# A change to a kernel

A Trainium2 kernel in Tile. Each change is traced through the code before it is run; then its result is given, and at the end why.

## The inputs

From the reference program:

~~~python
D_MODEL = 1024
BATCH = 1
SEQ = 512
DEPTH = 2
N_MIXERS = 3
MEM_LEN = 256
DA_HEADS = 8
DA_HEAD_DIM = 64
DA_QBLOCK = 128
ROPE_THETA = 10000.0
POOL_WINDOWS = (2, 4, 8, 16)
POOL_GROUPS = len(POOL_WINDOWS)
POOL_GROUP_DIM = D_MODEL // POOL_GROUPS
RET_HEADS = 4
RET_QK_DIM = D_MODEL // RET_HEADS
RET_V_DIM = 2 * RET_QK_DIM
RET_CHUNK = 128
XA_HEADS = 4
XA_HEAD_DIM = D_MODEL // XA_HEADS
D_FF = 2816
DEEPNORM_ALPHA = (2 * DEPTH) ** 0.25
DEEPNORM_BETA = (8 * DEPTH) ** -0.25
LN_EPS = 1e-5
N_DA = len(range(0, DEPTH, N_MIXERS))
N_POOL = len(range(1, DEPTH, N_MIXERS))
N_RET = len(range(2, DEPTH, N_MIXERS))
kernel_name = "hybrid_diffattn_pool_retention_deepnorm"
_drawn_inputs = setup_inputs
def setup_inputs(seed: int = 0) -> dict:
    key = jax.random.key(seed)
    ks = jax.random.split(key, 24)
    f32 = jnp.float32
    D, F = D_MODEL, D_FF
    nrm = lambda k, shape, std: jax.random.normal(k, shape, f32) * std
    x = nrm(ks[0], (BATCH, SEQ, D), 1.0)
    mem = nrm(ks[1], (BATCH, MEM_LEN, D), 1.0)
    offset = jax.random.randint(ks[2], (BATCH, 1), 0, 4096, dtype=jnp.int32)
    positions = (jnp.arange(SEQ, dtype=jnp.int32)[None, :] + offset).astype(jnp.int32)
    ffn_w_in = nrm(ks[3], (DEPTH, 2, D, 2 * F), D ** -0.5)
    ffn_w_out = nrm(ks[4], (DEPTH, 2, F, D), F ** -0.5 * DEEPNORM_BETA)
    ln_g = 1.0 + nrm(ks[5], (DEPTH, 4, D), 0.02)
    ln_b = nrm(ks[6], (DEPTH, 4, D), 0.02)
    da_w_qkv = nrm(ks[7], (N_DA, D, 3 * DA_HEADS * 2 * DA_HEAD_DIM), D ** -0.5)
    da_w_o = nrm(ks[8], (N_DA, DA_HEADS * 2 * DA_HEAD_DIM, D),
                 (DA_HEADS * 2 * DA_HEAD_DIM) ** -0.5 * DEEPNORM_BETA)
    da_lam_q = nrm(ks[9], (N_DA, 2, DA_HEAD_DIM), 0.1)
    da_lam_k = nrm(ks[10], (N_DA, 2, DA_HEAD_DIM), 0.1)
    da_subln_g = 1.0 + nrm(ks[11], (N_DA, 2 * DA_HEAD_DIM), 0.02)
    pool_w = nrm(ks[12], (N_POOL, POOL_GROUPS, POOL_GROUP_DIM, POOL_GROUP_DIM),
                 POOL_GROUP_DIM ** -0.5 * DEEPNORM_BETA)
    pool_b = nrm(ks[13], (N_POOL, POOL_GROUPS, POOL_GROUP_DIM), 0.02)
    pool_scale = 1.0 + nrm(ks[14], (N_POOL, D), 0.02)
    ret_w_qkvg = nrm(ks[15], (N_RET, D, 2 * RET_HEADS * RET_QK_DIM + 2 * RET_HEADS * RET_V_DIM),
                     D ** -0.5)
    ret_w_o = nrm(ks[16], (N_RET, RET_HEADS * RET_V_DIM, D),
                  (RET_HEADS * RET_V_DIM) ** -0.5 * DEEPNORM_BETA)
    xa_wq = nrm(ks[17], (DEPTH, D, D), D ** -0.5)
    xa_wkv = nrm(ks[18], (DEPTH, D, 2 * D), D ** -0.5)
    xa_wo = nrm(ks[19], (DEPTH, D, D), D ** -0.5 * DEEPNORM_BETA)
    return {"x": x, "mem": mem, "positions": positions,
            "ffn_w_in": ffn_w_in, "ffn_w_out": ffn_w_out, "ln_g": ln_g, "ln_b": ln_b,
            "da_w_qkv": da_w_qkv, "da_w_o": da_w_o, "da_lam_q": da_lam_q,
            "da_lam_k": da_lam_k, "da_subln_g": da_subln_g,
            "pool_w": pool_w, "pool_b": pool_b, "pool_scale": pool_scale,
            "ret_w_qkvg": ret_w_qkvg, "ret_w_o": ret_w_o,
            "xa_wq": xa_wq, "xa_wkv": xa_wkv, "xa_wo": xa_wo}
def setup_inputs(seed=0):
    import zlib
    import numpy as np
    out = dict(_drawn_inputs(seed))
    spreads = {}
    factors = {'da_lam_q': 8.0, 'da_subln_g': 23.537, 'pool_b': 4.029, 'pool_scale': 25.197}
    for name, (base, spread) in spreads.items():
        noise = np.random.default_rng([zlib.crc32(name.encode()), seed]).standard_normal(out[name].shape)
        drawn = base * np.exp(spread * noise) if base else spread * noise
        out[name] = __import__('jax').numpy.asarray(drawn.astype(out[name].dtype))
    for name, factor in factors.items():
        out[name] = (out[name] * factor).astype(out[name].dtype)
    return out
~~~

## The kernel

This version passes the check below.

~~~python
import math
from contextlib import ExitStack, contextmanager
import numpy as np
import concourse.bass as bass
import concourse.tile as tile
from concourse import mybir
F32 = mybir.dt.float32
F32R = mybir.dt.float32r
I32 = mybir.dt.int32
AF = mybir.ActivationFunctionType
ALU = mybir.AluOpType
AX = mybir.AxisListType
PSUM = bass.MemoryType.PSUM
P = 128
D = 1024
S = 512
NT = S // P
KC = D // P
DFF = 2816
FC = DFF // P
DEPTH = 2
MEM = 256
ALPHA = (2 * DEPTH) ** 0.25
EPS = 1e-5
DA_H = 8
DA_DK = 64
XA_H = 4
WINDOWS = (2, 4, 8, 16)
LAM_INIT = 0.8 - 0.6 * math.exp(-0.3 * 0)
NEG = -float(2.0**100)
BAND = P + 16
FFN_PARTS = (8, 6, 8)
GATES = {"ffn": (1, 2, 4, 4), "xa": (1, 2)}
INV_FREQ_BITS = (
    0x3F800000, 0x3F3FF911, 0x3F0FF59A, 0x3ED7E89B, 0x3EA1E89B, 0x3E72D423, 0x3E361887, 0x3E088D77,
    0x3DCCCCCD, 0x3D99940D, 0x3D6655C2, 0x3D2CBA15, 0x3D0186E3, 0x3CC2434F, 0x3C91AD39, 0x3C5A7BF2,
    0x3C23D70A, 0x3BF5B9B0, 0x3BB8449C, 0x3B8A2E77, 0x3B4F3E38, 0x3B1B690D, 0x3AE91528, 0x3AAEC98E,
    0x3A83126F, 0x3A44948C, 0x3A136A16, 0x39DD1725, 0x39A5CB60, 0x3978A815, 0x393A7753, 0x390BD472,
)
def _two_pi_pieces():
    two_pi = 2.0 * math.pi
    pieces, rest = [], two_pi
    for bits in (11, 11, 11):
        e = math.floor(math.log2(abs(rest)))
        unit = 2.0 ** (e - bits + 1)
        c = math.floor(rest / unit) * unit
        pieces.append(c)
        rest -= c
    pieces.append(rest)
    return pieces
def shape_constants():
    p = np.arange(P)
    ident = np.eye(P, dtype=np.float32)
    mask = np.where(p[None, :] > p[:, None], np.float32(NEG), np.float32(0.0)).astype(np.float32)
    quarter, half, e = (p // 32) % 2, (p // 16) % 2, p % 16
    inv = np.array(INV_FREQ_BITS, dtype=np.uint32).view(np.float32)
    rope = np.stack([inv[quarter * 16 + e], np.where(half == 0, -1.0, 1.0)], axis=1).astype(np.float32)
    band = np.zeros((P, 4, 2, BAND), np.float32)
    t = np.arange(BAND)
    for g, w in enumerate(WINDOWS):
        for first in (0, 1):
            cnt = np.minimum(t + 1, w) if first else np.full(BAND, w)
            inside = (t[None, :] >= p[:, None]) & (t[None, :] - p[:, None] < w)
            band[:, g, first, :] = inside * (np.float32(1.0) / cnt.astype(np.float32))[None, :]
            band[:, g, first, :P] -= ident
    return {"ident": ident, "mask": mask, "rope": rope, "band": band}
WAIT = object()
def drain(units):
    for _ in units:
        pass
class Trunk:
    def __init__(self, tc, a, out, upto=8):
        self.tc, self.nc, self.a, self.out, self.upto = tc, tc.nc, a, out, upto
        self.side, self.late, self.gates = [], [], []
    def split(self, hi, lo, src):
        return (
            self.nc.scalar.copy(hi, src),
            self.nc.vector.tensor_sub(lo, src, hi.bitcast(F32)),
        )
    def split_scaled(self, hi, lo, src, scale):
        self.nc.scalar.activation(hi, src, AF.Copy, scale=scale)
        self.nc.vector.scalar_tensor_tensor(
            lo, src, scale, hi.bitcast(F32), ALU.mult, ALU.subtract
        )
    def act(self, tag, shape=(P, S), dtype=F32R):
        return self.phase.tile(list(shape), dtype, tag=tag, name=tag, bufs=self.bufs[tag])
    def pair(self, tag, shape=(P, S)):
        return self.act(tag, shape), self.act(tag, shape)
    @contextmanager
    def phase_pool(self, gain, spare, **bufs):
        self.gain, self.spare = gain, spare
        with self.tc.tile_pool(name="phase", bufs=1, reuse_waits="tile") as p:
            self.phase, self.bufs = p, bufs
            yield
    def mm(self, name):
        return self.mmp.tile([P, S], F32, tag="mm", name=name)
    def aux(self, name):
        return self.auxp.tile([P, S], F32, tag="aux", name=name)
    def small(self, tag, shape=(P, 2)):
        return self.smallp.tile(list(shape), F32, tag=tag, name=tag)
    def tmp(self, tag, shape=(P, S)):
        return self.act(tag, shape, F32)
    def mm3(self, out, w, x, start, stop):
        mm = self.nc.tensor.matmul
        mm(out, w[0], x[0], start=start, stop=False)
        mm(out, w[0], x[1], start=False, stop=False)
        mm(out, w[1], x[0], start=False, stop=stop)
        return 3 * max(107, out.shape[-1] * 0.42)
    def weave(self, main, side, gap):
        self.clock, credit = 0, 0
        for ns in main:
            self.clock += ns
            credit += ns
            while credit >= gap:
                credit = 0 if next(side, WAIT) is WAIT else credit - gap
        self.clock = float("inf")
        drain(side)
    def raw(self, shape, src):
        t = self.rawp.tile([P] + list(shape), F32, tag="raw", name="raw")
        self.nc.sync.dma_start(t, src)
        return t
    def raw_cols(self, w, c0, width=256):
        raw = self.rawp.tile([P, 8, 256], F32, tag="raw", name="raw")
        self.nc.sync.dma_start(
            raw[:, :, :width], w[:, c0 : c0 + width].rearrange("(k p) n -> p k n", p=P)
        )
        return raw
    def split_weights(self, hi, lo, src):
        if not self.gates:
            return self.split(hi, lo, src)
        gate = self.gates.pop(0)
        act, dve = self.turned if gate == NT and not self.late else self.ends[min(gate, NT - 1)]
        with self.tc.issue_after(act.ins):
            self.nc.scalar.copy(hi, src)
        with self.tc.issue_after(dve.ins):
            self.nc.vector.tensor_sub(lo, src, hi.bitcast(F32))
    def hl(self, shape):
        return (
            self.wp.tile(shape, F32R, tag="wh", name="wh"),
            self.wp.tile(shape, F32R, tag="wl", name="wl"),
        )
    def cols(self, raw, j):
        w = self.hl([P, 8, P])
        self.split_weights(w[0], w[1], raw[:, :, j * P : (j + 1) * P])
        return w
    def cols_rope(self, raw, j):
        nc = self.nc
        w = self.hl([P, 8, P])
        for m in range(2):
            o = slice(m * 64, m * 64 + 64)
            i = slice(j * P + m * 64, j * P + m * 64 + 64)
            src = raw[:, :, i].rearrange("p k (h q e) -> p k q h e", h=2, q=2)
            hi = w[0][:, :, o].rearrange("p k (q h e) -> p k q h e", q=2, h=2)
            lo = w[1][:, :, o].rearrange("p k (q h e) -> p k q h e", q=2, h=2)
            nc.scalar.copy(hi, src)
            for q in range(2):
                nc.vector.tensor_sub(lo[:, :, q], src[:, :, q], hi[:, :, q].bitcast(F32))
        return w
    def wide(self, raw):
        got = []
        for j in range(0, 8, 4):
            t = self.hl([P, 4, 256])
            self.split_weights(t[0], t[1], raw[:, j : j + 4])
            got += [(t[0][:, i], t[1][:, i]) for i in range(4)]
        return got
    def rows(self, w, k0, kn, c0):
        got = []
        for k in range(0, kn, 4):
            n = min(4, kn - k)
            raw = self.rawp.tile([P, 4, S], F32, tag="raw", name="raw")
            r0 = (k0 + k) * P
            self.nc.sync.dma_start(
                raw[:, :n], w[r0 : r0 + n * P, c0 : c0 + S].rearrange("(k p) n -> p k n", p=P)
            )
            for j in range(0, n, 2):
                t = self.hl([P, 2, S])
                self.split_weights(t[0], t[1], raw[:, j : j + 2])
                got += [(t[0][:, i], t[1][:, i]) for i in range(2)]
        return got
    def xs(self, k, t0=0, t1=S):
        h, j = divmod(k, 4)
        return self.xh[h][:, j, t0:t1], self.xl[h][:, j, t0:t1]
    def project(self, out, w, parts=((0, S),)):
        for t0, t1 in parts:
            for k in range(KC):
                yield self.mm3(
                    out[:, t0:t1],
                    (w[0][:, k], w[1][:, k]),
                    self.xs(k, t0, t1),
                    start=k == 0,
                    stop=k == KC - 1,
                )
    def load_row(self, row):
        got = [self.tmp(self.gain) for _ in range(2)]
        for half, t in enumerate(got):
            src = row[None, half * S : (half + 1) * S]
            self.nc.sync.dma_start(t, src.to_broadcast([P, S]))
        return got
    def begin_ln(self, layer, i, scale):
        self.ln_scale = scale
        self.ln_gb = [self.load_row(self.a[n][layer, i]) for n in ("ln_g", "ln_b")]
        self.ends = []
        self.ln_next = ("pool" if layer else "da", "xa", "ffn", "ffn")[i]
        self.ln_sums = [
            self.smallp.tile([P, 2], F32, tag=f"sums{t}", name="sums") for t in range(NT)
        ]
        self.last_ln = layer * 4 + i + 1 == self.upto
        self.make_xt = not self.last_ln and not (layer == 1 and i == 0)
        if self.make_xt:
            self.new_xt()
    def ln_add(self, t, half, scale, ps):
        X = self.X[t][:, half * S : (half + 1) * S]
        self.nc.vector.scalar_tensor_tensor(
            X, X, scale, ps, ALU.mult, ALU.add, accum_out=self.ln_sums[t][:, half : half + 1]
        )
    def ln_token(self, t):
        nc, X = self.nc, self.X[t]
        g, b = self.ln_gb
        s = self.ln_sums[t]
        mean, var, rstd = (self.small(n, (P, 1)) for n in ("mean", "var", "rstd"))
        nc.vector.tensor_scalar(mean, s[:, 0:1], s[:, 1:2], -1.0 / D, ALU.add, ALU.mult)
        sq = self.act(self.spare, (P, D), mybir.dt.bfloat16)
        square = nc.scalar.activation(sq, X, AF.Square, bias=mean, accum_out=var)
        nc.gpsimd.tensor_scalar(var, var, 1.0 / D, EPS * self.ln_scale**2, ALU.mult, ALU.add)
        nc.gpsimd.tensor_tensor(rstd, var, self.mhalf[:, 0:1], ALU.pow)
        for half in range(2):
            c = slice(half * S, (half + 1) * S)
            nc.vector.scalar_tensor_tensor(
                X[:, c], X[:, c], mean, g[half], ALU.add, ALU.mult
            )
            end = nc.vector.scalar_tensor_tensor(
                X[:, c], X[:, c], rstd, b[half], ALU.mult, ALU.add
            )
            if self.last_ln:
                nc.sync.dma_start(self.out[t * P : (t + 1) * P, c], X[:, c])
        self.ends.append((square, end))
        if t == NT - 1:
            self.gates = list(GATES.get(self.ln_next, ()))
        if self.make_xt:
            self.late.append(t)
    def turn_late(self, wait=0):
        while self.late[wait:]:
            t = self.late.pop(0)
            for half in range(2):
                self.turn(t, half)
    def new_xt(self):
        self.xh = [self.xtp.tile([P, 4, S], F32R, tag="xh", name="xh") for _ in range(2)]
        self.xl = [self.xtp.tile([P, 4, S], F32R, tag="xl", name="xl") for _ in range(2)]
    def turn(self, t, half, two_pass=None):
        pt = self.aux("pt").rearrange("p (c n) -> p c n", c=4)
        c0 = half * S
        self.transpose4(pt, [self.X[t][:, c0 + j * P : c0 + (j + 1) * P] for j in range(4)])
        o = slice(t * P, (t + 1) * P)
        self.turned = self.split(self.xh[half][:, :, o], self.xl[half][:, :, o], pt)
    def transpose4(self, pt, blocks):
        for j, b in enumerate(blocks):
            self.nc.tensor.transpose(pt[:, j], b, self.ident)
    def to_tokens(self, parts, w, k0, kn, first, last, scale):
        nc = self.nc
        order = [(half, t) for half in range(2) for t in range(NT)]
        ws = [None, None]
        if last and kn == 4:
            order.sort(key=lambda x: x[1])
        for half, t in order:
            c, o = slice(half * S, (half + 1) * S), slice(t * P, (t + 1) * P)
            if t == 0:
                ws[half] = self.rows(w, k0, kn, half * S)
            ps = self.mm("ps")
            for k in range(kn):
                h = parts[k]
                yield self.mm3(ps, (h[0][:, o], h[1][:, o]), ws[half][k], k == 0, k == kn - 1)
            if last:
                self.ln_add(t, half, scale if first else 1.0, ps)
                if half == 1:
                    if t < NT - 1:
                        self.turn_late()
                    self.ln_token(t)
            else:
                X = self.X[t][:, c]
                nc.vector.scalar_tensor_tensor(
                    X, X, scale if first else 1.0, ps, ALU.mult, ALU.add
                )
    def ffn(self, layer, j, ln):
        nc = self.nc
        w_in, w_out = self.a["ffn_w_in"][layer, j], self.a["ffn_w_out"][layer, j]
        c = 0
        for n, width in enumerate(FFN_PARTS):
            k0, hs = c, []
            for c in range(k0, k0 + width):
                if self.first:
                    raw_g, raw_u = self.first.pop(0)
                elif layer + j == 0 and c == 1:
                    raw_g, raw_u = (self.raw_cols(w_in, k + P, P) for k in (0, DFF))
                elif c % 2 == 0:
                    raw_g = self.raw_cols(w_in, c * P)
                    raw_u = self.raw_cols(w_in, DFF + c * P)
                start = layer + j + c == 0
                i = c % 2 if c > 1 or layer + j else 0
                wg, wu = (self.cols(r, i) for r in (raw_g, raw_u))
                g, u = self.mm("g"), self.mm("u")
                if c == 0:
                    for p in ((0, 2 * P), (2 * P, S)):
                        drain(self.project(g, wg, (p,)))
                        self.turn_late(0 if start else 1)
                        drain(self.project(u, wu, (p,)))
                        self.turn_late()
                else:
                    drain(self.project(g, wg))
                    drain(self.project(u, wu))
                s = self.tmp("silu")
                nc.scalar.activation(s, g, AF.Silu)
                h = self.tmp("gu")
                nc.vector.tensor_tensor(h, s, u, ALU.mult)
                hi, lo = self.pair("h")
                self.split(hi, lo, h)
                hs.append((hi, lo))
            c += 1
            last = n == len(FFN_PARTS) - 1
            if last:
                self.begin_ln(layer, ln, 2.0)
            drain(self.to_tokens(hs, w_out, k0, width, n == 0, last, 2.0 * ALPHA))
    def rope_tables(self):
        nc = self.nc
        C, Sn = self.ropeC, self.ropeS
        pi32 = self.act("rope", dtype=I32)
        nc.sync.dma_start(pi32, self.a["positions"].to_broadcast([P, S]))
        ang, k, kh, r = (self.tmp("rope") for _ in range(4))
        V = nc.vector
        V.tensor_copy(ang, pi32)
        V.tensor_scalar(ang, ang, self.rope[:, 0:1], None, ALU.mult)
        M = float(1.5 * 2**23)
        def rounded(dst, src, by):
            V.tensor_scalar(dst, src, float(np.float32(by)), M, ALU.mult, ALU.add)
            V.tensor_scalar(dst, dst, M, None, ALU.subtract)
        def less(m, c):
            V.scalar_tensor_tensor(r, m, -c, r, ALU.mult, ALU.add)
        c1, c2, c3, c4 = _two_pi_pieces()
        rounded(k, ang, 1.0 / (2.0 * math.pi))
        rounded(kh, k, 1.0 / 4096.0)
        V.tensor_copy(r, ang)
        kl = ang
        V.scalar_tensor_tensor(kl, kh, -4096.0, k, ALU.mult, ALU.add)
        for c in (c1, c2, c3):
            less(kh, 4096.0 * c)
            less(kl, c)
        less(k, c4)
        rounded(k, r, 1.0 / (2.0 * math.pi))
        for c in (c1, c2, c3 + c4):
            less(k, c)
        pi = float(np.nextafter(np.float32(math.pi), np.float32(0.0)))
        V.tensor_scalar(r, r, pi, -pi, ALU.min, ALU.max)
        nc.scalar.activation(Sn, r, AF.Sin, scale=self.rope[:, 1:2])
        V.scalar_tensor_tensor(k, r, -1.0, r, ALU.mult, ALU.max)
        V.tensor_scalar(k, k, -1.0, float(np.float32(math.pi / 2)), ALU.mult, ALU.add)
        nc.scalar.activation(C, k, AF.Sin)
    def lam(self):
        nc = self.nc
        lq = self.tmp("p", (P, 2, DA_DK))
        lk = self.tmp("p", (P, 2, DA_DK))
        nc.sync.dma_start(lq, self.a["da_lam_q"][0][None].to_broadcast([P, 2, DA_DK]))
        nc.sync.dma_start(lk, self.a["da_lam_k"][0][None].to_broadcast([P, 2, DA_DK]))
        nc.vector.tensor_tensor(lq, lq, lk, ALU.mult)
        d = self.ropep.tile([P, 2], F32, name="lam_d")
        nc.vector.tensor_reduce(d, lq, AX.X, ALU.add)
        nc.scalar.activation(d, d, AF.Exp)
        n = self.ropep.tile([P, 1], F32, name="nlam")
        nc.vector.tensor_sub(n, d[:, 0:1], d[:, 1:2])
        nc.vector.tensor_scalar(n, n, LAM_INIT, -1.0, ALU.add, ALU.mult)
        return n
    def da_values(self, h):
        raw = self.raw_cols(self.a["da_w_qkv"][0], 2 * D + h * P)
        ws = self.wide(raw)
        vs = []
        for t in range(0, NT, 2):
            ps = self.mm("v").rearrange("p (t n) -> p t n", t=2)
            for i in range(2):
                o = (t + i) * P
                for k in range(KC):
                    yield self.mm3(ps[:, i], self.xs(k, o, o + P), ws[k], k == 0, k == KC - 1)
            self.turn_late()
            v = self.act("v", (P, 2, 2, 2, P))
            ps = ps.rearrange("p t (h n) -> p t h n", h=2)
            self.split(v[:, :, :, 0], v[:, :, :, 1], ps)
            vs += [v[:, i] for i in range(2)]
        return vs
    def da_rope(self, ps, scale):
        nc = self.nc
        t1, t2 = self.tmp("rt"), self.tmp("rt")
        nc.vector.stream_shuffle(t2, ps, [(i + 16) % 32 for i in range(32)])
        nc.vector.tensor_tensor(t1, ps, self.ropeC, ALU.mult)
        nc.gpsimd.tensor_tensor(t2, t2, self.ropeS, ALU.mult)
        nc.gpsimd.tensor_tensor(t1, t1, t2, ALU.add)
        r = self.pair("qk")
        self.split_scaled(r[0], r[1], t1, scale)
        return r
    def da_scores(self, st, i):
        nc = self.nc
        q, k, n = st["q"], st["k"], (i + 1) * P
        qi, kn = slice(i * P, n), slice(0, n)
        mx, sm, cf = self.small("mx"), self.small("sm"), self.small("cf", (P, 1))
        rc = st["rc"][:, i]
        sc = [self.aux("sc")[:, :n] for m in range(2)]
        mm = nc.tensor.matmul
        for m in range(2):
            r = slice(m * DA_DK, (m + 1) * DA_DK)
            mm(sc[m], q[0][r, qi], k[0][r, kn], start=True, stop=False)
            mm(sc[m], q[0][r, qi], k[1][r, kn], start=False, stop=False)
            mm(sc[m], q[1][r, qi], k[0][r, kn], start=False, stop=False)
            mm(sc[m][:, n - P :], self.identr, self.maskr, start=False, stop=True)
        p = [self.tmp("p")[:, :n] for m in range(2)]
        for m in range(2):
            nc.vector.tensor_reduce(mx[:, m : m + 1], sc[m], AX.X, ALU.max, negate=True)
            nc.scalar.activation(
                p[m], sc[m], AF.Exp, bias=mx[:, m : m + 1], accum_out=sm[:, m : m + 1]
            )
        nc.vector.reciprocal(rc, sm)
        nc.vector.scalar_tensor_tensor(cf, sm[:, 0:1], self.nlam, rc[:, 1:2], ALU.mult, ALU.mult)
        nc.vector.scalar_tensor_tensor(p[0], p[1], cf, p[0], ALU.mult, ALU.add)
        st["p", i] = p[0]
    def da_turn(self, st, i):
        pt = self.aux("pt").rearrange("p (c n) -> p c n", c=NT)
        p = st.pop(("p", i))
        self.transpose4(pt, [p[:, j * P : (j + 1) * P] for j in range(i + 1)])
        a = self.pair("a", (P, NT, P))
        self.split(a[0][:, : i + 1], a[1][:, : i + 1], pt[:, : i + 1])
        st["a", i] = a
    def da_out(self, st, i):
        nc = self.nc
        if i == 0:
            st["o"] = self.tmp("o", (P, NT, P))
        if i % 2 == 0:
            st["po"] = self.aux("po").rearrange("p (i s e) -> p i s e", i=2, s=2)
        a, o, po, mm = st.pop(("a", i)), st["o"], st["po"], nc.tensor.matmul
        for j in range(i + 1):
            v = st["v"][j][:, st["h"] % 2]
            mm(po[:, i % 2], a[0][:, j], v, start=j == 0, stop=False)
            mm(po[:, i % 2, 0], a[1][:, j], v[:, 0], start=False, stop=j == i)
        if i % 2 == 0:
            return
        o2 = o[:, i - 1 : i + 1]
        nc.scalar.copy(o2, po[:, :, 1])
        nc.vector.tensor_tensor(o2, o2, po[:, :, 0], ALU.add)
        if i < NT - 1:
            return
        sq, f = self.small("sq", (P, NT)), self.small("f", (P, NT))
        for i in range(NT):
            nc.scalar.activation(po[:, 0, 0], o[:, i], AF.Square, accum_out=sq[:, i : i + 1])
        G, r0 = nc.gpsimd, st["rc"][:, :, 0]
        G.tensor_tensor(f, sq, r0, ALU.mult)
        G.tensor_tensor(f, f, r0, ALU.mult)
        G.tensor_scalar(f, f, 1.0 / P, EPS, ALU.mult, ALU.add)
        G.tensor_tensor(f, f, self.mhalf, ALU.pow)
        G.tensor_tensor(f, f, r0, ALU.mult)
        st["f"] = f
    def da_scale(self, st):
        o, f = st["o"], st["f"]
        for i in range(NT):
            self.nc.scalar.activation(o[:, i], o[:, i], AF.Copy, scale=f[:, i : i + 1])
    def da_turn_out(self, st):
        pt, o = self.aux("pt"), st.pop("o")
        self.transpose4(pt.rearrange("p (c n) -> p c n", c=NT), [o[:, i] for i in range(NT)])
        hi, lo = self.pair("oT")
        self.split_scaled(hi, lo, pt, self.subg)
        return hi, lo
    def da_main(self):
        w, w_o = self.a["da_w_qkv"][0], self.a["da_w_o"][0]
        for h in range(DA_H):
            if h % 2 == 0:
                vs = yield from self.da_values(h)
                rq, rk = self.raw_cols(w, h * P), self.raw_cols(w, D + h * P)
            q = self.mm("q")
            yield from self.project(q, self.cols_rope(rq, h % 2))
            q = self.da_rope(q, DA_DK**-0.5)
            k = self.mm("k")
            yield from self.project(k, self.cols_rope(rk, h % 2))
            k = self.da_rope(k, 1.0)
            rc = self.small("rc", (P, NT, 2))
            self.heads.append((self.clock, {"h": h, "q": q, "k": k, "v": vs, "rc": rc}))
        yield from self.to_tokens(self.oT[:4], w_o, 0, 4, True, False, ALPHA)
    def da_side(self):
        n = DA_H * NT
        for s in range(n + 6):
            h, i = divmod(s, NT)
            if s < n:
                while h >= len(self.heads) or self.clock < self.heads[h][0] + 6000:
                    yield WAIT
                self.da_scores(self.heads[h][1], i)
                yield
            h, i = divmod(s - 2, NT)
            if 0 <= s - 2 < n:
                self.da_turn(self.heads[h][1], i)
                yield
            h, i = divmod(s - 3, NT)
            if 0 <= s - 3 < n:
                self.da_out(self.heads[h][1], i)
                yield
            h, i = divmod(s - 4, NT)
            if 0 <= s - 4 < n and i == NT - 1:
                self.da_scale(self.heads[h][1])
                yield
            h, i = divmod(s - 5, NT)
            if 0 <= s - 5 < n and i == NT - 1:
                self.oT[h] = self.da_turn_out(self.heads[h][1])
                yield
    def diff_attention(self, layer, ln):
        self.nlam = self.lam()
        self.heads, self.oT = [], [None] * DA_H
        self.weave(self.da_main(), self.da_side(), 1000)
        self.load_memory()
        self.begin_ln(layer, ln, 1.0)
        drain(self.to_tokens(self.oT[4:], self.a["da_w_o"][0], 4, 4, False, True, ALPHA))
    def pool_mixer(self, layer, ln):
        nc, L = self.nc, self.layerp
        w = self.a["pool_w"][0].rearrange("g k n -> (g k) n")
        sc, bs = (L.tile([P, D], F32, name=n) for n in ("pool_scale", "pool_bias"))
        nc.sync.dma_start(sc, self.a["pool_scale"].to_broadcast([P, D]))
        nc.sync.dma_start(
            bs, self.a["pool_b"].rearrange("l g c -> l (g c)").to_broadcast([P, D])
        )
        bandh, bandf = (L.tile([P, 4, BAND], F32R, name=n) for n in ("bandh", "bandf"))
        bandl = L.tile([P, 4, 16], F32R, name="bandl")
        braw = self.raw([4, 2, BAND], self.a["band"])
        nc.scalar.copy(bandh, braw[:, :, 0])
        nc.scalar.copy(bandf, braw[:, :, 1])
        nc.vector.tensor_sub(bandl, braw[:, :, 1, :16], bandf[:, :, :16].bitcast(F32))
        nc.gpsimd.tensor_tensor(bs, bs, sc, ALU.mult)
        wg = []
        raw = self.raw([KC, 256], w.rearrange("(k p) n -> p k n", p=P))
        for g in range(4):
            r = raw[:, 2 * g : 2 * g + 2]
            f = sc[:, None, g * 256 : (g + 1) * 256].to_broadcast([P, 2, 256])
            nc.vector.tensor_tensor(r, r, f, ALU.mult)
        for j in range(2):
            t = self.hl([P, 4, 256])
            self.split(t[0], t[1], raw[:, 4 * j : 4 * j + 4])
            wg += [(t[0][:, i], t[1][:, i]) for i in range(4)]
        self.new_xt()
        xs = [[], []]
        for t in range(NT):
            for half in range(2):
                j = 2 * (t % 2) + half
                x = self.xh[t // 2][:, j], self.xl[t // 2][:, j]
                self.split(x[0], x[1], self.X[t][:, half * S : (half + 1) * S])
                xs[half].append(x)
            nc.scalar.mul(self.X[t], self.X[t], ALPHA)
            nc.gpsimd.tensor_tensor(self.X[t], self.X[t], bs, ALU.add)
        zero = L.tile([P, P], F32R, name="zero")
        nc.vector.tensor_scalar(zero, bandh[:, 0, :P].bitcast(F32), 0.0, None, ALU.mult)
        pooled = []
        mm = nc.tensor.matmul
        yield
        for c in range(KC):
            g = c // 2
            half, o = c // 4, slice((c % 4) * P, (c % 4 + 1) * P)
            pp = self.aux("pp")
            mm(pp, zero, self.xh[half][:, 0], start=True, stop=False)
            for t in range(NT):
                xh, xl = (x[:, o] for x in xs[half][t])
                n = BAND if t < NT - 1 else P
                out = pp[:, t * P : t * P + n]
                m = (bandf if t == 0 else bandh)[:, g, :n]
                mm(out, xh, m, start=False, stop=False)
                if t == 0:
                    mm(out[:, :16], xh, bandl[:, g], start=False, stop=False)
                mm(out, xl, m, start=False, stop=t == NT - 1)
            q = self.pair("pooled")
            self.split(q[0], q[1], pp)
            pooled.append(q)
            yield
        self.begin_ln(layer, ln, 1.0)
        for t in range(NT):
            o = slice(t * P, (t + 1) * P)
            for half in range(2):
                ps = self.aux("ps")
                for j in range(2):
                    g = half * 2 + j
                    for k in range(2):
                        q = pooled[2 * g + k]
                        self.mm3(
                            ps[:, j * 256 : (j + 1) * 256],
                            (q[0][:, o], q[1][:, o]),
                            wg[2 * g + k],
                            k == 0,
                            k == 1,
                        )
                self.ln_add(t, half, 1.0, ps)
                yield
            self.turn_late()
            self.ln_token(t)
    def load_memory(self):
        nc = self.nc
        raw = self.rawp.tile([P, 2, D], F32, tag="raw", name="mem")
        nc.sync.dma_start(raw, self.a["mem"][0].rearrange("(m p) d -> p m d", p=P))
        self.memT = []
        for c in range(0, KC, 2):
            pt = self.aux("pt").rearrange("p (c m n) -> p c m n", c=2, m=2)
            for i in range(2):
                for m in range(2):
                    self.nc.tensor.transpose(
                        pt[:, i, m], raw[:, m, (c + i) * P : (c + i + 1) * P], self.ident
                    )
            t = tuple(self.memp.tile([P, 2, MEM], F32R, name=f"mem{c}{n}") for n in "hl")
            self.split(t[0], t[1], pt.rearrange("p c m n -> p c (m n)"))
            self.memT += [(t[0][:, i], t[1][:, i]) for i in range(2)]
    def xa_kv(self, w, h):
        nc = self.nc
        rk = self.raw_cols(w, h * 256)
        ps = self.mm("pk").rearrange("p (c n) -> p c n", c=2)
        for j in range(2):
            wk = self.cols(rk, j)
            for k in range(KC):
                yield self.mm3(
                    ps[:, j], (wk[0][:, k], wk[1][:, k]), self.memT[k], k == 0, k == KC - 1
                )
        kv = lambda: tuple(
            self.kvp.tile([P, 2, MEM], F32R, tag="kv", name="kv", bufs=8) for _ in range(2)
        )
        kt = kv()
        self.turn_late()
        self.split(kt[0], kt[1], ps)
        wv = self.wide(self.raw_cols(w, D + h * 256))
        ps = self.mm("pv").rearrange("p (m n) -> p m n", m=2)
        for m in range(2):
            o = slice(m * P, (m + 1) * P)
            for k in range(KC):
                mt = self.memT[k]
                yield self.mm3(ps[:, m], (mt[0][:, o], mt[1][:, o]), wv[k], k == 0, k == KC - 1)
        v = kv()
        self.split(v[0], v[1], ps)
        return kt, v
    def xa_head(self, qs, kt, v):
        nc = self.nc
        pT = [self.pair("pT") for _ in range(2)]
        ps = []
        for tt in range(0, NT, 2):
            sc = self.aux("xs").rearrange("p (t n) -> p t n", t=2)
            for i in range(2):
                o = slice((tt + i) * P, (tt + i + 1) * P)
                for c in range(2):
                    q = qs[c]
                    self.mm3(
                        sc[:, i], (q[0][:, o], q[1][:, o]), (kt[0][:, c], kt[1][:, c]), c == 0, c == 1
                    )
            mx, sm, rc = self.small("mx"), self.small("sm"), self.small("rx")
            nc.vector.tensor_reduce(mx, sc, AX.X, ALU.max, negate=True)
            p = self.tmp("p", (P, 2, MEM))
            for i in range(2):
                nc.scalar.activation(
                    p[:, i], sc[:, i], AF.Exp, bias=mx[:, i : i + 1], accum_out=sm[:, i : i + 1]
                )
            nc.vector.reciprocal(rc, sm)
            for i in range(2):
                nc.vector.tensor_scalar(p[:, i], p[:, i], rc[:, i : i + 1], None, ALU.mult)
            ps.append(p)
            yield
        for tt in range(0, NT, 2):
            p = ps[tt // 2]
            pt = self.aux("pt").rearrange("p (m i n) -> p m i n", m=2, i=2)
            for m in range(2):
                for i in range(2):
                    nc.tensor.transpose(pt[:, m, i], p[:, i, m * P : (m + 1) * P], self.ident)
            for m in range(2):
                o = slice(tt * P, (tt + 2) * P)
                self.split(pT[m][0][:, o], pT[m][1][:, o], pt[:, m].rearrange("p i n -> p (i n)"))
            yield
        for c in range(2):
            e = slice(c * P, (c + 1) * P)
            po = self.aux("xo")
            for m in range(2):
                self.mm3(po, (v[0][:, m, e], v[1][:, m, e]), pT[m], m == 0, m == 1)
            o = self.pair("oT")
            self.split(o[0], o[1], po)
            self.oT.append(o)
            yield
    def early_kv(self, layer, heads):
        for h in range(heads):
            self.kv.append((yield from self.xa_kv(self.a["xa_wkv"][layer], h)))
    def xa_main(self, layer):
        wq, wkv = self.a["xa_wq"][layer], self.a["xa_wkv"][layer]
        early = len(self.kv)
        for h in range(XA_H):
            if h >= len(self.kv):
                self.kv.append((yield from self.xa_kv(wkv, h)))
            kt, v = self.kv[h]
            raw = self.raw_cols(wq, h * 256)
            qs = []
            ws = [self.cols(raw, c) for c in range(2)]
            ps = [self.mm("xq") for c in range(2)]
            for p in ((0, 2 * P), (2 * P, S)) if self.late else ((0, S),):
                for c in range(2):
                    yield from self.project(ps[c], ws[c], (p,))
                    self.turn_late(1 - c)
            for c in range(2):
                q = self.pair("q")
                self.split_scaled(q[0], q[1], ps[c], (D // XA_H) ** -0.5)
                qs.append(q)
            self.heads.append((self.clock, (qs, kt, v)))
            if 0 < early and h + early < XA_H:
                self.kv.append((yield from self.xa_kv(wkv, h + early)))
        yield from self.to_tokens(self.oT, self.a["xa_wo"][layer], 0, 4, True, False, ALPHA)
    def xa_side(self):
        for h in range(XA_H):
            while h >= len(self.heads) or self.clock < self.heads[h][0] + 3000:
                yield WAIT
            yield from self.xa_head(*self.heads[h][1])
    def cross_attention(self, layer, ln):
        bufs = dict(q=8, p=4, pT=6, oT=10)
        if layer == 0:
            self.kv = []
            with self.phase_pool("q", "p", kv=8, **bufs):
                self.kvp = self.phase
                self.xa(layer, ln)
        else:
            with self.phase_pool("q", "p", **bufs):
                self.xa(layer, ln)
            self.close_side()
    def xa(self, layer, ln):
        self.heads, self.oT = [], []
        self.weave(self.xa_main(layer), self.xa_side(), 3000)
        self.begin_ln(layer, ln, 1.0)
        drain(self.to_tokens(self.oT[4:], self.a["xa_wo"][layer], 4, 4, False, True, ALPHA))
    def run(self):
        tc, nc, a = self.tc, self.nc, self.a
        with ExitStack() as ctx:
            pool = lambda name, bufs, **k: ctx.enter_context(tc.tile_pool(name=name, bufs=bufs, **k))
            self.constp = pool("const", 1)
            self.tokp = pool("tok", 1)
            self.xtp = pool("xt", 2)
            self.rawp = pool("raw", 2)
            self.wp = pool("w", 5)
            self.smallp = pool("small", 4)
            self.memp = pool("mem", 1)
            self.mmp = pool("mm", 2, space=PSUM)
            self.auxp = pool("aux", 6, space=PSUM)
            c = lambda shape, name, dt=F32: self.constp.tile(shape, dt, name=name)
            self.X = [self.tokp.tile([P, D], F32, name=f"X{t}") for t in range(NT)]
            load_x = lambda t: nc.sync.dma_start(self.X[t], a["x"][0, t * P : (t + 1) * P, :])
            w_in = a["ffn_w_in"][0, 0]
            raw_g = self.raw_cols(w_in, 0, P)
            self.ident = c([P, P], "ident")
            nc.sync.dma_start(self.ident, a["ident"])
            load_x(0)
            load_x(1)
            self.first = [(raw_g, self.raw_cols(w_in, DFF, P))]
            load_x(2)
            load_x(3)
            self.mhalf = c([P, NT], "mhalf")
            nc.gpsimd.memset(self.mhalf, -0.5)
            self.new_xt()
            self.late = list(range(NT))
            self.turn_late(2)
            stages = (self.ffn_first, self.mixer, self.cross_attention, self.ffn_second)
            for i in range(self.upto):
                layer, ln = divmod(i, 4)
                stages[ln](layer, ln)
            while self.side:
                self.close_side()
    def side_pool(self, name):
        self.side.append(self.tc.tile_pool(name=name, bufs=1, side="right"))
        return self.side[-1].__enter__()
    def close_side(self):
        self.side.pop().__exit__(None, None, None)
    def ffn_first(self, layer, ln):
        bufs = dict(h=20, silu=2, gu=2)
        if layer == 0:
            self.ropep = self.side_pool("rope")
            with self.phase_pool("h", "silu", **bufs, rope=5, mask=1):
                self.ffn(layer, 0, ln)
                self.da_constants()
        else:
            self.kvp = self.side_pool("kv")
            self.layerp = self.side_pool("pool")
            with self.phase_pool("h", "silu", h=18, silu=2, gu=2):
                self.ffn(layer, 0, ln)
    def ffn_second(self, layer, ln):
        with self.phase_pool("h", "silu", h=20, silu=2, gu=2):
            self.ffn(layer, 1, ln)
    def mixer(self, layer, ln):
        if layer == 0:
            with self.phase_pool("v", "rt", v=4, qk=8, rt=2, p=4, a=4, o=1, oT=12):
                self.diff_attention(layer, ln)
            self.close_side()
        else:
            with self.phase_pool("pooled", "sq", pooled=20, sq=1):
                side = self.pool_mixer(layer, ln)
                next(side)
                self.kv = []
                self.weave(self.early_kv(layer, 2), side, 800)
            self.close_side()
    def da_constants(self):
        nc, a = self.nc, self.a
        c = lambda shape, name, dt=F32: self.ropep.tile(shape, dt, name=name)
        self.rope = c([P, 2], "rope")
        nc.sync.dma_start(self.rope, a["rope"])
        self.ropeC, self.ropeS = c([P, S], "ropeC"), c([P, S], "ropeS")
        self.rope_tables()
        m = self.tmp("mask", (P, P))
        nc.sync.dma_start(m, a["mask"])
        self.maskr, self.identr = c([P, P], "maskr", F32R), c([P, P], "identr", F32R)
        nc.vector.tensor_copy(self.maskr, m)
        nc.vector.tensor_copy(self.identr, self.ident)
        self.subg = c([P, 1], "subg")
        nc.sync.dma_start(self.subg, a["da_subln_g"].rearrange("a p -> p a"))
        nc.vector.tensor_scalar(self.subg, self.subg, 1.0 - LAM_INIT, None, ALU.mult)
_INS = [
    "x", "mem", "positions", "ffn_w_in", "ffn_w_out", "ln_g", "ln_b", "da_w_qkv", "da_w_o",
    "da_lam_q", "da_lam_k", "da_subln_g", "pool_w", "pool_b", "pool_scale",
    "xa_wq", "xa_wkv", "xa_wo",
]
def kernel(**inputs):
    import concourse.bacc as _bacc
    from concourse.bass_utils import run_bass_kernel_spmd as _run
    nc = _bacc.Bacc("TRN2", target_bir_lowering=False, num_devices=1)
    given = {n: np.asarray(inputs[n]) for n in _INS}
    given.update(shape_constants())
    arrays, aps = {}, {}
    for name, a in given.items():
        a = np.ascontiguousarray(a)
        arrays[f"in_{name}_dram"] = a
        aps[name] = nc.dram_tensor(
            f"in_{name}_dram", a.shape, mybir.dt.from_np(a.dtype), kind="ExternalInput"
        ).ap()
    out = nc.dram_tensor("out_0_dram", (1, S, D), F32, kind="ExternalOutput").ap()
    with tile.TileContext(nc) as tc:
        Trunk(tc, aps, out[0]).run()
    r = _run(nc, [arrays], core_ids=[0])
    return r.results[0]["out_0_dram"]
~~~

## The check

Each version is built for the chip and then run in the instruction-level simulator with its race detector on. The run must end, and the outputs must be finite and agree with the reference within bounds. A version can fail by a data race, a semaphore race, a deadlock, NaN or inf, wrong values, a read of memory that it has not written, or a refusal by the build. The simulator fills memory that was never written with NaN and refuses most reads of bytes that still belong to an earlier tile. Tile gives a tile its slot at its first write; tiles of one tag take their slots in the order in which the code first writes them, while other ready work may be reordered; a deadlock over slots is found when the kernel is built. The race detector takes semaphore waits and drains, with what follows from them, as order. Queue order serves between TensorE's matmuls and transposes, except in the row-tile case below; on another engine it does not order a compute instruction's write after an earlier compute instruction's read, whatever the distance. It also counts as data races, when nothing orders them, two engines on one PSUM bank and 32-partition quadrant, reads included; two matmuls from different row tiles of one tiling mode into one bank and quadrant; and two Pool instructions in which different Q7 cores both read or both write the same 16 partitions, the cores being counted from each operand's start partition. A wait on an engine's compute instruction covers its earlier compute instructions. Most reads of SBUF or PSUM bytes last written under another tensor's name are refused, padding included.

## Change 1, to the kernel above

~~~diff
--- before.py
+++ after.py
@@ -29,6 +29,8 @@
 LAM_INIT = 0.8 - 0.6 * math.exp(-0.3 * 0)
 NEG = -float(2.0**100)
 BAND = P + 16
+VFIRST, LEAD, LEAD2, GAP = 2, 6000, 6000, 900
+HALVES = (slice(0, DA_DK), slice(DA_DK, P))
 FFN_PARTS = (8, 6, 8)
 GATES = {"ffn": (1, 2, 4, 4), "xa": (1, 2)}
 INV_FREQ_BITS = (
@@ -367,10 +369,9 @@
         nc.vector.tensor_sub(n, d[:, 0:1], d[:, 1:2])
         nc.vector.tensor_scalar(n, n, LAM_INIT, -1.0, ALU.add, ALU.mult)
         return n
-    def da_values(self, h):
+    def da_values(self, h, vs):
         raw = self.raw_cols(self.a["da_w_qkv"][0], 2 * D + h * P)
         ws = self.wide(raw)
-        vs = []
         for t in range(0, NT, 2):
             ps = self.mm("v").rearrange("p (t n) -> p t n", t=2)
             for i in range(2):
@@ -382,17 +383,35 @@
             ps = ps.rearrange("p t (h n) -> p t h n", h=2)
             self.split(v[:, :, :, 0], v[:, :, :, 1], ps)
             vs += [v[:, i] for i in range(2)]
-        return vs
-    def da_rope(self, ps, scale):
+    def da_rope(self, ps):
         nc = self.nc
         t1, t2 = self.tmp("rt"), self.tmp("rt")
         nc.vector.stream_shuffle(t2, ps, [(i + 16) % 32 for i in range(32)])
         nc.vector.tensor_tensor(t1, ps, self.ropeC, ALU.mult)
         nc.gpsimd.tensor_tensor(t2, t2, self.ropeS, ALU.mult)
         nc.gpsimd.tensor_tensor(t1, t1, t2, ALU.add)
-        r = self.pair("qk")
-        self.split_scaled(r[0], r[1], t1, scale)
-        return r
+        return t1
+    def da_query(self, ps):
+        nc, t = self.nc, self.da_rope(ps)
+        got = [self.act("qk") for m in range(2)]
+        scale = DA_DK**-0.5
+        for m, q in enumerate(got):
+            here, there = HALVES[m], HALVES[1 - m]
+            nc.scalar.activation(q[here], t[here], AF.Copy, scale=scale)
+            nc.vector.scalar_tensor_tensor(
+                q[there], t[here], scale, q[here].bitcast(F32), ALU.mult, ALU.subtract
+            )
+        return got
+    def da_key(self, ps):
+        nc, t = self.nc, self.da_rope(ps)
+        got = [self.act("qk") for m in range(2)]
+        lo = self.act("qk")
+        for m, k in enumerate(got):
+            here, there = HALVES[m], HALVES[1 - m]
+            nc.scalar.copy(k[here], t[here])
+            nc.vector.tensor_sub(lo[here], t[here], k[here].bitcast(F32))
+            nc.scalar.copy(k[there], k[here].bitcast(F32))
+        return got, lo
     def da_scores(self, st, i):
         nc = self.nc
         q, k, n = st["q"], st["k"], (i + 1) * P
@@ -402,10 +421,9 @@
         sc = [self.aux("sc")[:, :n] for m in range(2)]
         mm = nc.tensor.matmul
         for m in range(2):
-            r = slice(m * DA_DK, (m + 1) * DA_DK)
-            mm(sc[m], q[0][r, qi], k[0][r, kn], start=True, stop=False)
-            mm(sc[m], q[0][r, qi], k[1][r, kn], start=False, stop=False)
-            mm(sc[m], q[1][r, qi], k[0][r, kn], start=False, stop=False)
+            r = HALVES[m]
+            mm(sc[m], q[m][:, qi], k[0][m][:, kn], start=True, stop=False)
+            mm(sc[m], q[m][r, qi], k[1][r, kn], start=False, stop=False)
             mm(sc[m][:, n - P :], self.identr, self.maskr, start=False, stop=True)
         p = [self.tmp("p")[:, :n] for m in range(2)]
         for m in range(2):
@@ -464,25 +482,29 @@
         return hi, lo
     def da_main(self):
         w, w_o = self.a["da_w_qkv"][0], self.a["da_w_o"][0]
-        for h in range(DA_H):
-            if h % 2 == 0:
-                vs = yield from self.da_values(h)
-                rq, rk = self.raw_cols(w, h * P), self.raw_cols(w, D + h * P)
-            q = self.mm("q")
-            yield from self.project(q, self.cols_rope(rq, h % 2))
-            q = self.da_rope(q, DA_DK**-0.5)
-            k = self.mm("k")
-            yield from self.project(k, self.cols_rope(rk, h % 2))
-            k = self.da_rope(k, 1.0)
-            rc = self.small("rc", (P, NT, 2))
-            self.heads.append((self.clock, {"h": h, "q": q, "k": k, "v": vs, "rc": rc}))
+        for n in range(0, DA_H, 2):
+            vs = []
+            if n < VFIRST:
+                yield from self.da_values(n, vs)
+            rq, rk = self.raw_cols(w, n * P), self.raw_cols(w, D + n * P)
+            for h in range(n, n + 2):
+                q = self.mm("q")
+                yield from self.project(q, self.cols_rope(rq, h % 2))
+                q = self.da_query(q)
+                k = self.mm("k")
+                yield from self.project(k, self.cols_rope(rk, h % 2))
+                k = self.da_key(k)
+                rc = self.small("rc", (P, NT, 2))
+                self.heads.append((self.clock, {"h": h, "q": q, "k": k, "v": vs, "rc": rc}))
+            if not vs:
+                yield from self.da_values(n, vs)
         yield from self.to_tokens(self.oT[:4], w_o, 0, 4, True, False, ALPHA)
     def da_side(self):
         n = DA_H * NT
         for s in range(n + 6):
             h, i = divmod(s, NT)
             if s < n:
-                while h >= len(self.heads) or self.clock < self.heads[h][0] + 6000:
+                while h >= len(self.heads) or self.clock < self.heads[h][0] + (LEAD if h < DA_H - 2 else LEAD2):
                     yield WAIT
                 self.da_scores(self.heads[h][1], i)
                 yield
@@ -492,6 +514,8 @@
                 yield
             h, i = divmod(s - 3, NT)
             if 0 <= s - 3 < n:
+                while len(self.heads[h][1]["v"]) < NT:
+                    yield WAIT
                 self.da_out(self.heads[h][1], i)
                 yield
             h, i = divmod(s - 4, NT)
@@ -505,7 +529,7 @@
     def diff_attention(self, layer, ln):
         self.nlam = self.lam()
         self.heads, self.oT = [], [None] * DA_H
-        self.weave(self.da_main(), self.da_side(), 1000)
+        self.weave(self.da_main(), self.da_side(), GAP)
         self.load_memory()
         self.begin_ln(layer, ln, 1.0)
         drain(self.to_tokens(self.oT[4:], self.a["da_w_o"][0], 4, 4, False, True, ALPHA))
@@ -777,7 +801,7 @@
             self.ffn(layer, 1, ln)
     def mixer(self, layer, ln):
         if layer == 0:
-            with self.phase_pool("v", "rt", v=4, qk=8, rt=2, p=4, a=4, o=1, oT=12):
+            with self.phase_pool("v", "rt", v=4, qk=10, rt=2, p=4, a=4, o=1, oT=12):
                 self.diff_attention(layer, ln)
             self.close_side()
         else:
~~~

### Trace

1. Hunks in order.
 - Constants `VFIRST, LEAD, LEAD2, GAP` and `HALVES`.
 - `da_values` fills a caller's list `vs`.
 - `da_rope` returns `t1` (tag "rt"). `da_query` makes two "qk" tiles, `da_key` three.
 - `da_scores` uses one K=128 and one K=64 matmul per map, plus the mask.
 - `da_main` computes values after the two heads for n ≥ 2.
 - `da_side` waits until `v` has NT entries. The gap goes from 1000 to 900.
 - The phase pool goes from `qk=8` to `qk=10`.

2. Algebra of the scores. For m=0, `q[0][0:64]` holds the rounded scaled query, and `q[0][64:128]` holds `t[0:64]*scale - q[0:64]`, its remainder. `k[0][0:64]` and `k[0][64:128]` both hold the rounded key of rows 0..63. The K=128 product gives hi·hi + lo·hi. The second matmul takes `q[m][r]` against `k[1][r]`, which is `lo` on the same rows, and gives hi·lo. For m=1, `here` is 64..127, the remainder lies in 0..63, and r = 64..127 picks hi and `lo[64:128]`. The same three terms as before are summed, and every partition of all five tiles is written before use. Values agree.

3. Operands. `q[there]` is written from `t[here]` and `q[here]`; both SBUF inputs start at the same partition (0 or 64), so the two-quadrant hang on VectorE has no A instruction here. Only the output shifts, by 64 partitions. `nc.scalar.copy(k[there], k[here].bitcast(F32))` shifts likewise and rounds an already rounded value, which leaves it unchanged. Outputs are F32R tiles, as matmul operands were before. The added VectorE and ScalarE neighbours read what another instruction wrote, and Tile tracks those accesses and places the waits.

4. Do the PE row tiles collide? `sc[0]` and `sc[1]` are separate `aux` banks. In one bank the order is full array, then one 64-row tile, then full array. Only one 64-row tile ever writes a bank within a group, so no two row tiles of one mode meet there. The first matmul starts with `start=True` over the n columns, and the rest accumulate.

5. Value list. For n=0, `n < VFIRST` fills `vs` first, and `if not vs` is then false. For n=2, 4, 6 the heads carry the empty list, and `vs += ...` extends that same object. Could `da_out` index an empty list? `while len(self.heads[h][1]["v"]) < NT: yield WAIT` closes that. `drain(side)` starts only after the last `da_values(6, vs)`, so it cannot spin on WAIT. "v" has 4 slots, two per pair of heads, enough for the old and the new pair.

6. Pacing. A project costs 8 · 645 ≈ 5161, and `da_values` ≈ 10322. Head 0 is appended at 20645, head 1 at 30967, head 2 at 41289, head 3 at 51612; values(2) end at 61934. Scores(0,3) are traced near 31100, before head 2's query at 36128. Scores(1,3) come near 46000, beside head 3's query at 46450. Should that query be traced first, scores(1,3) still need nothing from it: its blocked write holds "rt", while the scores use "aux", "p" and small tiles. A middle trip: scores(3,3) near 73600 against head 5's query at 77418. The last: scores(5,3) near 104600 against 108385.

7. "oT" has 12 slots, six heads. `turn_out` of head 6 now comes near 141000, while the token projection of `oT[:4]` ends near 144500, so the oT(6) write waits on matmuls traced later. Those matmuls need `mm`, `raw`, `w` and `oT[0..3]`, none of which hangs on oT(6). One "aux" slot is held meanwhile and five are left. No cycle. "raw" now runs rq, rk, v per later pair; each is released by its own weight splits.

8. Five "qk" tiles per head and two heads explain `qk=10`. The pool grows by 2 · 2048 = 4096 bytes per partition. Is there room? In this phase, bytes per partition:
 - phase: v 4·4096 = 16384; qk 10·2048 = 20480; rt 4096; p 8192; a 8192; o 2048; oT 24576. Sum 83968.
 - const: 512 + 32 = 544. tok: 4·4096 = 16384.
 - xt: two tags, 2·8192 each = 32768. raw: 2·8192 = 16384.
 - w: two tags, 5·4096 each = 40960.
 - mem: 8 tiles of 2·256·4 = 2048, 16384.
 - small: 14 tags (sums0..3, mean, var, rstd, mx, sm, cf, rc, sq, f, rx) · 4 · 32 = 1792.
 - rope side pool: ropeC and ropeS 4096, maskr and identr 1024, four padded small tiles 128. Sum 5248.

9. Running total: 83968 + 544 + 16384 = 100896; + 32768 = 133664; + 16384 = 150048; + 40960 = 191008; + 16384 = 207392; + 1792 = 209184; + 5248 = 214432. The Trainium skill, on its SBUF page, gives 224 KiB active minus 16 KiB of DMA-descriptor scratch, 208 KiB, which is 212992 bytes. The new total is 1440 above it. With `qk=8` it is 210336, which fits with 2656 to spare, so the passing code does not contradict the count.

10. Does any pool close earlier and free the bytes? `ropep` stays open until `self.close_side()` after the phase. `memp` is opened in `run` for the whole kernel, and `load_memory` is called inside this phase. `xtp`, `wp` and `rawp` are global too. The "v" slots also serve the layer-norm rows, so nothing is added or saved there. The other phases are smaller: layer 1's first feed-forward part sums to 125216 + 45056 + 16384 + 13568 = 200224. The excess stands, provided that the scratch is fully reserved and pools keep their whole size; the builder's allocator is not printed.

11. Weighing. The arithmetic, list hand-over, row tiles and slot order show no fault. The one finding is space: two added 2 KiB slots in the fullest phase exceed 208 KiB by 1440 bytes, and it would be met at build, before any simulation. The remaining doubt is whether the limit is exactly that number. The forecast is a refusal by the build for lack of SBUF.

Verdict before the run: the build refuses it (chance of passing: 33 in 100).

### Result

The version was refused by the build.

~~~text
ValueError: Not enough space for pool "phase" with 82 kb per partition, max_allocated=0 in MemoryType.SB. There was 80.4375 kb per partition left
  Pool allocated at kernel.py:94
  line 849, in kernel: Trunk(tc, aps, out[0]).run()
  line 748, in run: with ExitStack() as ctx:
~~~

## Trying a fix

Steps 8 and 9 found this: the 82 kb asked for is their 83968-byte phase pool with `qk=10`. The message leaves 80.4375 kb, 82368 bytes, so the pool is 1600 bytes too large. Giving back one 2048-byte "qk" slot covers that; the layout stays.

~~~diff
--- before.py
+++ after.py
@@ -802,5 +802,5 @@
     def mixer(self, layer, ln):
         if layer == 0:
-            with self.phase_pool("v", "rt", v=4, qk=10, rt=2, p=4, a=4, o=1, oT=12):
+            with self.phase_pool("v", "rt", v=4, qk=9, rt=2, p=4, a=4, o=1, oT=12):
                 self.diff_attention(layer, ln)
             self.close_side()
~~~

Nine slots make the pool 81920 bytes, 448 below the space left. Now the fifth tile of a head, `k[1]`, waits for `da_scores(h-1, 3)`, often traced later. Those scores need "aux", "p" and small tiles, and neither the held "rt" tile nor the pair's values, so no cycle appears. The remaining risk is a slot deadlock at build, or a later fault that the refusal hid. Chance of passing: 80 in 100.

The patched version passed the check.

The patched version passed, so at the check one 2048-byte "qk" slot less cures the overflow, and the slot deadlock named in the forecast did not occur at build; the patched version was not run on a chip. All five tiles per head and the K=128 matmul stay. The patch gives up full double buffering of two heads' "qk" tiles: The fifth tile that a head first writes may wait for the earlier head's last scores. That tile is `got[1]` in `da_key`, which `da_scores` reads as `k[0][1]`. The forecast's `k[1]` is `lo`, which is first written before it.

## Why change 1 failed

A pool takes, for each tag, its `bufs` times its largest tile, and it is refused when that sum exceeds what the pools open at that moment leave in a partition. The sizes are in the `phase_pool` call and the tile shapes. Before the change `qk=8` made this pool 4096 bytes smaller, 79872 bytes, and it fitted with 2496 to spare.

On a chip. The build refuses this version, so no program exists and nothing reaches a chip.

The trace in hindsight. The forecast was right, and steps 8 and 9 decided it.

Step 9, "The new total is 1440 above it": the message gives 1600. Step 9, "fits with 2656 to spare": it is 2496. Step 11 repeats "exceed 208 KiB by 1440 bytes". The 160 bytes between the two lie outside the phase pool, and no printed line names them.

Step 10 rested on the allocator, which is not printed. The result settles that doubt and the one in step 11 about the limit, as far as this verdict needs. The algebra, the row tiles and the list hand-over were left as they were in the patched version, which passed. Its slot order was run with nine "qk" slots, not with the ten of the change.

To carry over. When a change raises a tag's `bufs`, enlarges its largest tile or adds a tag or a pool, add up every pool open at that moment in bytes per partition against the 208 KiB that the Trainium skill's SBUF page leaves. Allow for a few hundred bytes that no printed line shows.
